# A change to a kernel

A Trainium2 kernel in raw Bass. Each change is traced through the code before it is run; then its result is given, and at the end why.

## The inputs

From the reference program:

~~~python
D_MODEL = 1024
BATCH = 1
SEQ = 256
DEPTH = 2
CHUNK = 64
CONV_CH = 512
CONV_WIDTH = 3
GLA_HEADS = 4
GLA_DK = 64
GLA_DV = 128
GLA_KW = GLA_HEADS * GLA_DK
GLA_VW = GLA_HEADS * GLA_DV
GATE_RANK = 16
GATE_NORMALIZER = 16.0
GATE_LOG_MIN = -1.0
MIX_WIDTH = CONV_CH + GLA_VW
IN_WIDTH = 3 * CONV_CH + 2 * GLA_KW + 2 * GLA_VW + GATE_RANK
IN_SPLITS = (
    CONV_CH,
    2 * CONV_CH,
    3 * CONV_CH,
    3 * CONV_CH + GLA_KW,
    3 * CONV_CH + 2 * GLA_KW,
    3 * CONV_CH + 2 * GLA_KW + GLA_VW,
    3 * CONV_CH + 2 * GLA_KW + 2 * GLA_VW,
)
D_FF = 2816
N_EXPERTS = 8
TOP_K = 2
D_FF_EXPERT = 2816
N_DENSE = (DEPTH + 1) // 2
N_MOE = DEPTH // 2
DEEPNORM_ALPHA = (2.0 * DEPTH) ** 0.25
DEEPNORM_BETA = (8.0 * DEPTH) ** -0.25
LN_EPS = 1e-5
RMS_EPS = 1e-6
N_A = DEPTH // 2
N_B = DEPTH - N_A
PLE_DIM = 256
FOX_HEADS = 16
FOX_HEAD_DIM = D_MODEL // FOX_HEADS
FOX_IN = 3 * D_MODEL + FOX_HEADS
FOX_GATE_BIAS = 3.0
MLA_HEADS = 16
QK_NOPE_DIM = 128
BLOCK_Q = 128
def setup_inputs(seed=0):
    out = dict(first_inputs(seed))
    for name, value in second_inputs(seed + 1).items():
        if name != "x":
            out[name + "_2"] = value
    return out
def setup_inputs(seed=0):
    import zlib
    import numpy as np
    out = dict(_drawn_inputs(seed))
    spreads = {}
    factors = {'gk_b': 8.0,
     'gla_norm_w': 5.828,
     'ple_b_gate_2': 8.0,
     'fox_b_f_2': 44.576,
     'mla_q_norm_2': 8.0,
     'kv_norm_2': 8.0}
    for name, (base, spread) in spreads.items():
        noise = np.random.default_rng([zlib.crc32(name.encode()), seed]).standard_normal(out[name].shape)
        drawn = base * np.exp(spread * noise) if base else spread * noise
        out[name] = __import__('jax').numpy.asarray(drawn.astype(out[name].dtype))
    for name, factor in factors.items():
        out[name] = (out[name] * factor).astype(out[name].dtype)
    return out
~~~

## The kernel

This version passes the check below. Parts that the changes do not touch are left out, as marked.

~~~python
from contextlib import ExitStack
from functools import partial
import numpy as np
import concourse.bass as bass
from concourse import mybir
F32 = mybir.dt.float32
F32R = mybir.dt.float32r
U32 = mybir.dt.uint32
ALU = mybir.AluOpType
ACT = mybir.ActivationFunctionType
AX = mybir.AxisListType
P = 128
S = 256
T = S // P
D = 1024
KD = D // P
# ... lines 17 to 34 left out
NU = FF // FU
# ... lines 36 to 49 left out
RW = 2
RD = 2
WSLOT = 4096
DSLOT = 2048
NEED_WIDE = 16
# ... lines 55 to 123 left out
    half = ROPE // 2
# ... lines 125 to 159 left out
        new.g, new.tg = self.g + e.get("g", 0), self.tg + e.get("tg", 0)
# ... lines 161 to 163 left out
        new.free, new.src = self.free + e.get("free", 0), self.src + e.get("src", 0)
        new.ln, new.lo = self.ln + e.get("ln", 0), self.lo + e.get("lo", 0)
        new.lin = self.lin + e.get("lin", 0)
        return new
def stages():
    plan = [("start", 0), ("ada", 0)]
    for l in range(DEPTH):
        plan += [("turned", l), ("modT", l), ("gla", l), ("trs8", "src"), ("out1", ("w_out", l)),
                 ("ln", ("mod", 2)), ("mod", 3), ("trs8", "src")]
        plan += [("ffn", "dense")] if l % 2 == 0 else [("router", 0), ("moe", 0)]
        plan += [("ln", ("mod", 5))]
        plan += [("adasum", l + 1)] if l + 1 < DEPTH else []
    for i in range(DEPTH):
        plan += [("trs8", "x")] + ([("kvdown", 0)] if i else []) + [("ffn", ("ffn1", i)), ("ln", ("half", 0))]
        plan += [("kvturn", 0), ("tr8", "x"), ("mla", 0), ("out2", ("mla", 0))] if i else \
                [("trs8", "x"), ("fox", 0), ("out1", ("fox", 0))]
# ... lines 180 to 186 stand in the diff
    tallies = [Tally()]
    for kind, _ in plan:
        tallies.append(tallies[-1].after(kind))
    steps = [(kind, arg, t, plan[max(i - 1, 0)][0]) for i, ((kind, arg), t) in enumerate(zip(plan, tallies))]
    def woven(i):
        kinds = [plan[j][0] if j < len(plan) else None for j in range(i, i + 4)]
        if kinds[0] == "ln" and kinds[1] == "trs8":
# ... lines 194 to 199 left out
    tied = {woven(i): i for i in range(len(plan)) if woven(i)}
# ... lines 201 to 204 left out
    def split_in_tail(i):
        return plan[i][0] == "ffn" and plan[i + 2][0] == "trs8" and plan[i + 3][0] in ("fox", "ple")
    def split_early(i):
        kind, _, n, _ = steps[i + 1 + (plan[i + 1][0] == "kvdown")]
        if kind in ("gla", "fox", "out1", "out2", "ple", "ffn"):
            return kind, n
        return None, None
    with ExitStack() as ctx:
        def sb(name, cols, dt=F32, rows=P):
            return ctx.enter_context(nc.sbuf_tensor(name, [rows, cols], dt))
        def sem(name):
            return ctx.enter_context(nc.semaphore(name))
        G = ctx.enter_context(nc.psum_tensor("G", [P, 2, 512], F32))
        TB = ctx.enter_context(nc.psum_tensor("TB", [P, 2, 512], F32))
        A = ctx.enter_context(nc.psum_tensor("A", [P, 4, 512], F32))
        wide = [sb(f"wide{i}", WSLOT) for i in range(RW)]
# ... lines 221 to 223 left out
        lnp = sb("ln_params", 2 * D)
# ... lines 225 to 238 left out
        BIG = 2 * 4096
        ARENA = BIG + 15360 + 768
        arena = sb("arena", ARENA)
        arena_at = nc.sbuf_base - 4 * ARENA
        def split_tensor(name, cols, at):
            return nc.alloc_sbuf_tensor_at(name, [P, cols], F32R, offset=at)
        uh = split_tensor("u_hi", KD * S, arena_at)
        ul = split_tensor("u_lo", KD * S, arena_at + 4 * 2048)
# ... lines 247 to 254 left out
        tail_hi = split_tensor("tail_hidden_hi", S, hbuf_at + 4 * T * FU)
        tail_lo = split_tensor("tail_hidden_lo", S, hbuf_at + 4 * (T * FU + S))
        piece_at = [arena_at + 4 * at for at in (*(BIG + 1024 * j for j in (6, 7, 8, 9, 10, 11, 12, 13, 2, 3, 4)), 6144)]
        w_hi = [split_tensor(f"w_hi{j}", 1024, piece_at[2 * j]) for j in range(6)]
        w_lo = [split_tensor(f"w_lo{j}", 1024, piece_at[2 * j + 1]) for j in range(6)]
        l_hi = [sb(f"l_hi{j}", 1024, F32R) for j in range(2)]
        l_lo = [sb(f"l_lo{j}", 1024, F32R) for j in range(2)]
# ... lines 262 to 264 left out
        kv_lo = [split_tensor("latent_w_lo0", 4 * KV_COLS, l_at + 4 * KD * KV_COLS),
                 split_tensor("latent_w_lo1", 4 * KV_COLS, arena_at + 4 * 6144)]
        gate_hi = split_tensor("gate_w_hi", 1024, arena_at + 4 * 4096)
        gate_lo = split_tensor("gate_w_lo", 1024, arena_at + 4 * 5120)
        def fox_tiles(p):
            return ([*zip(l_hi, l_lo)] + [(gate_hi, gate_lo), (o_hi[1], o_lo[1])])[p]
        def ple_tiles(p):
            return ([*zip(l_hi, l_lo)] + [(gate_hi, gate_lo), (w_hi[3], w_lo[3])]
# ... lines 273 to 278 stand in the diff
            if chunks == 2 and c == 0 and q >= 2:
                return w_hi[q], w_lo[q]
            return l_hi[q % 2], l_lo[q % 2]
        acc_cols = [nc.alloc_sbuf_tensor_at("ada_sums0", [P, ADA_COLS], F32, offset=l_at),
                    nc.alloc_sbuf_tensor_at("ada_sums1", [P, ADA_COLS], F32, offset=pack_at)]
        row_slot = [nc.alloc_sbuf_tensor_at("ada_row0", [P, ADA_COLS], F32, offset=l_at + 4 * ADA_COLS),
                    nc.alloc_sbuf_tensor_at("ada_row1", [P, ADA_COLS], F32, offset=arena_at + 4 * 4096)]
# ... lines 286 to 296 left out
        def area(at, *shape):
            size = 1
            for s in shape:
                size *= s
            v = arena[:, at:at + size]
            if len(shape) == 2:
                v = v.rearrange("p (a b) -> p a b", a=shape[0])
            if len(shape) == 3:
                v = v.rearrange("p (a b c) -> p a b c", a=shape[0], b=shape[1])
            return v
        uT = area(0, 16, S)
        src = area(4096, T, D)
# ... lines 309 to 316 left out
        gk = area(7680, T, KW)
        mod = area(BIG, 6, D)
        proj = area(BIG + 6144, T, 3088)
# ... lines 320 to 325 stand in the diff
        low_hi = split_tensor("gla_low_hi", KD * RANK, arena_at + 4 * (BIG + 14880))
        low_lo = split_tensor("gla_low_lo", KD * RANK, arena_at + 4 * (BIG + 15008))
        cqT = area(2048, 3, S)
        ckvT = area(BIG + 15360, 2, S)
        krT = area(BIG + 15872, S)
        moe_sum = area(BIG, T, D)
# ... lines 332 to 394 left out
        g_done = sem("g_done")
        g_read = sem("g_read")
        t_done = sem("t_done")
        t_evac = sem("t_evac")
        acc_done = sem("acc_done")
        acc_free = sem("acc_free")
        down_used = sem("down_used")
        act_ready = sem("act_ready")
# ... lines 403 to 407 left out
        wide_full = [sem(f"wide_full{i}") for i in range(RW)]
        wide_full2 = [sem(f"wide_full2_{i}") for i in range(RW)]
# ... lines 410 to 450 left out
        gla_y = sem("gla_half_ready")
        gla_z = sem("conv_terms_ready")
        gla_conv = sem("conv_sums")
        gla_conv_read = sem("conv_sums_read")
# ... lines 455 to 469 left out
        norm_folded = sem("norm_and_modulation_folded")
# ... lines 471 to 477 left out
        hi_ready = sem("hi_ready")
        lo_ready = sem("lo_ready")
# ... lines 480 to 511 left out
        lin_used = sem("lin_used")
        cond_ready = sem("cond_ready")
        ada_used = sem("ada_used")
        ada_rows_ready = sem("ada_rows_ready")
# ... lines 516 to 585 left out
        def _(sp):
# ... lines 587 to 595 left out
            def fill(view_k, kt, cols, freed_by):
                w = state_w["w"]
                dst = wide[w % RW][:, 0:kt * cols].rearrange("p (k c) -> p k c", k=kt)
# ... lines 599 to 613 left out
            def fill_ada(l):
# ... lines 615 to 625 left out
                if l == 0:
                    sp.dma_start(con[:, :], I["con"]).then_inc(s_con, 16)
                for i in range(2, 4):
                    fill_mini(l, i, 0, GROUP_0_DOWN[i], i - 1)
            def mixer_half(l, c, half, n):
                w = state_w["w"]
                v = kview(I["w_in"][l])[:, :, GLA_CHUNKS[c] * 512:(GLA_CHUNKS[c] + 1) * 512] if c < 6 else \
# ... lines 633 to 639 stand in the diff
                    state_w["w"] = w + 1
            def load_up(slot, gate, up, at):
                gv = wide[slot][:, :].rearrange("p (k h f) -> p k h f", k=KD, h=2)
                sp.dma_start(gv[:, :, 0], kview(gate)[:, :, bass.ds(at, FU)]).then_inc(wide_full[slot], 16)
                sp.dma_start(gv[:, :, 1], kview(up)[:, :, bass.ds(at, FU)]).then_inc(wide_full2[slot], 16)
# ... lines 645 to 647 left out
            for index, (kind, arg, n, _) in enumerate(steps):
# ... lines 649 to 701 left out
                elif kind == "moe":
                    gates, ups, dns = I["moe_w_gate"][0], I["moe_w_up"][0], I["moe_w_down"][0]
                    sp.wait_ge(ada_used, ADA_ROWS * DEPTH)
                    def load_piece(p, at):
                        what, e, u, q = PIECES[at]
                        dst, full, j, ring = raw_piece(n, at)
# ... lines 708 to 758 left out
        def _(pe):
# ... lines 760 to 772 left out
            def tok(t):
                return slice(t * P, (t + 1) * P)
# ... lines 775 to 784 left out
            def transposes(tg, blocks):
                open_t(tg)
                for b, block_in in enumerate(blocks):
                    last = nc.tensor.transpose(TB[:, tg % 2, b * P:(b + 1) * P], block_in, ident)
                return last.then_inc(t_done, 1)
# ... lines 790 to 828 left out
            uhv = uh[:, :].rearrange("p (k s) -> p k s", k=KD)
            ulv = ul[:, :].rearrange("p (k s) -> p k s", k=KD)
            hthv = hth[:, :].rearrange("p (f s) -> p f s", f=2)
            htlv = htl[:, :].rearrange("p (f s) -> p f s", f=2)
            def mm3(o, a_hi, a_lo, b_hi, b_lo, start, stop):
                mm(o, a_hi, b_hi, start, False)
                mm(o, a_hi, b_lo, False, False)
                return mm(o, a_lo, b_hi, False, stop)
            def keep_clock(count, bank, cols=512):
                for _ in range(count):
                    mm(bank[:, 0:cols], ident, con[:, 0:cols], True, True)
# ... lines 840 to 873 left out
            def out_product(n, chunks, act_hi, act_lo, kpp, out_of, banks=0, first=False):
                def piece(c, q, tiles):
                    if banks and c == 0:
                        pe.wait_ge(acc_free, n.free - banks + max(banks // 2 + (banks == 4), (kpp * (q + 1) - 1) // 4 + 1))
                    hi, lo = (v[:, :].rearrange("p (k c) -> p k c", k=kpp) for v in out_tiles(chunks, c, q))
                    for kk in range(kpp):
                        k = kpp * q + kk
                        for t in tiles:
                            last = mm3(out_of(c, t), act_hi[:, k, tok(t)], act_lo[:, k, tok(t)], hi[:, kk, :], lo[:, kk, :],
                                       k == 0, k == 4 * kpp - 1)
                    return last
                if first:
                    pe.wait_ge(lo_ready, n.lo + 1)
                    piece(0, 0, range(T)).then_inc(lin_used, 1)
                    return
                for c in range(chunks - 1):
                    for q in range(2 if chunks == 2 else 4):
                        if banks and (c, q) == (0, 0):
                            continue
                        pe.wait_ge(lo_ready, n.lo + 4 * c + q + 1)
                        piece(c, q, range(T)).then_inc(lin_used, 1)
                for t in range(T):
                    if chunks == 2:
                        for q in (2, 3):
                            pe.wait_ge(lo_ready, n.lo + q + 1)
                            last = piece(0, q, (t,))
                            if t:
                                last.then_inc(lin_used, 1)
                    for q in range(4):
# ... lines 903 to 908 stand in the diff
                if kind == "out1":
                    out_product(n, 2, uhv, ulv, 2, lambda c, b: A[:, 2 * b + c, :], banks=2, first=first)
                else:
                    out_product(n, 4, yh[:, :].rearrange("p (k s) -> p k s", k=2 * KD),
                                yl[:, :].rearrange("p (k s) -> p k s", k=2 * KD), 4,
                                lambda c, b: A[:, 2 * b + c // 2, (c % 2) * 256:(c % 2 + 1) * 256], banks=4, first=first)
            def fox_head(n, turn):
                def values(t, which, q):
                    if t == 0:
                        pe.wait_ge(*((lo_ready, n.lo + q + 1) if which == "weight_low" else (hi_ready, n.lo + q + 1)))
                    if q % 2 == 0:
                        if which == "low":
                            pe.wait_ge(t_evac, n.tg - 3 + 2 * t + q // 2)
# ... lines 922 to 1347 left out
            def run_all(n, i):
# ... lines 1349 to 1358 left out
                def down_product(e, u):
# ... lines 1360 to 1362 left out
                    for q in range(unit_chunks(u)):
                        at = PIECE_AT["down", e, u, q]
                        pe.wait_ge(lo_ready, i * PAIR + (n.lo + at + 1))
                        for t in range(T):
                            for half in range(2):
                                cols = slice(half * 512, half * 512 + 512)
                                rows = slice(q * S + t * P, q * S + t * P + P)
# ... lines 1370 to 1431 left out
            for index, (kind, arg, n, before) in enumerate(steps):
# ... lines 1433 to 1461 left out
                elif kind == "tr8":
                    if plan[index + 1][0] == "mla":
                        pe.wait_ge(t_evac, n.tg)
                        kv_up(n, 0)
                    fill = CLOCK_FILL.get(index, (0, 0, 0))
                    pe.wait_ge(g_read, n.g)
                    for t in range(T):
                        keep_clock(fill[t], G[:, 1, :])
                        pe.wait_ge(src_ready, n.src - T + t + 1)
# ... lines 1471 to 1495 stand in the diff
                    if n.g:
                        pe.wait_ge(g_read, n.g - behind_ple)
                    if late_half(index):
                        ple = plan[index + 1]
# ... lines 1500 to 1515 left out
                elif kind == "gla":
# ... lines 1517 to 1597 left out
                    def between(c, q):
# ... lines 1599 to 1624 left out
                            heads_out(0)
                        if p == 16:
                            heads_out(1)
                        if p == 20:
# ... lines 1629 to 1645 stand in the diff
                    pe.wait_ge(t_evac, n.tg)
                    pe.wait_ge(dve_ready, n.dve)
                    pe.wait_ge(g_read, n.g)
                    full = pe.value_load(crowded[0:1, 0:1], min_val=0, max_val=1)
                    with pe.If(full == 0):
                        run_packed(n)
                    with pe.Else():
                        pe.wait_ge(acc_free, n.free)
# ... lines 1654 to 1656 left out
                elif kind == "router":
                    pe.wait_ge(t_evac, n.tg)
# ... lines 1659 to 1765 left out
        def _(act):
# ... lines 1767 to 1769 left out
            def link(ins):
                step[0] += 1
                ins.then_inc(act_step, 1)
                act.wait_ge(act_step, step[0])
# ... lines 1774 to 1823 left out
            def rounder(n, past, third_free, by_tile=False):
                def piece(j, c, q):
                    if q < 4:
                        w = n.w + j
                        act.wait_ge(wide_full[w % RW], ring_count((c - j) + past, w, RW, NEED_WIDE))
                        act.wait_ge(wide_full2[w % RW], ring_count((c - j) + past, w, RW, NEED_WIDE))
                        raw = wide[w % RW][:, q * 1024:(q + 1) * 1024]
                        if q < 3:
                            act.wait_ge(up_used, (c + past) * 3 + (3 * n.d - 2 + q)) if j or n.d else None
                        else:
                            third_free(j, c)
                        if j == 0 and q < 2 and n.d:
                            act.wait_ge(down_used, past + n.d)
                        to = w_hi[q]
                    else:
                        d = n.d + j
                        act.wait_ge(down_full[d % RD], ring_count((c - j) + past, d, RD, 16))
                        raw = down[d % RD][:, (q - 4) * 1024:(q - 3) * 1024]
                        if by_tile and j == NU - 1:
                            act.wait_ge(up_used, 3 * (n.d + j) + (q - 4) + 1)
                            to = w_hi[q - 4]
                        else:
                            if n.d or j:
                                act.wait_ge(down_used if q == 5 else down0_used, (c + past) + n.d)
                            to = w_hi[q]
                    nc.scalar.activation(to[:, :], raw, ACT.Copy).then_inc(hi_ready, 1)
# ... lines 1850 to 1955 left out
            def run_dense(n, tail, late):
                piece = dense_rounder(n)
# ... lines 1958 to 1963 left out
                def turned_tile(t):
# ... lines 1965 to 1967 left out
                    to = tail_hi[:, :].rearrange("p (f s) -> p f s", f=2) if t else \
# ... lines 1969 to 2022 left out
            def ple_piece(n, p):
                w = n.w + p // 4
                act.wait_ge((wide_full2 if p % 4 > 1 else wide_full)[w % RW], NEED_WIDE * (w // RW + 1))
# ... lines 2026 to 2029 left out
                nc.scalar.activation(ple_tiles(p)[0][:, :], wide[w % RW][:, p % 4 * 1024:(p % 4 + 1) * 1024], ACT.Copy) \
                    .then_inc(hi_ready, 1)
            def fox_piece(n, p):
# ... lines 2033 to 2038 stand in the diff
                kind, _, m, _ = steps[index + 3]
                if kind == "ple":
                    return partial(ple_piece, m)
                return partial(fox_piece, m)
            for index, (kind, arg, n, before) in enumerate(steps):
                if kind == "start":
                    act.wait_ge(c_turned, 1)
                    nc.scalar.activation(condT, TB[:, 0, 0:KD], ACT.Silu).then_inc(cond_ready, 1)
                elif kind in ("ada", "adasum"):
                    act.wait_ge(s_low, 16 * (arg + 1))
                    nc.scalar.activation(low_hi[:, :], low_raw, ACT.Copy).then_inc(gla_low_hi, 1)
                elif kind == "modT":
                    for i in range(4):
                        act.wait_ge(mod_done, KD * arg + 2 * i + 2)
                        nc.scalar.activation(uh[:, 2 * i * S:(2 * i + 2) * S], flat(area(4096, KD, S)[:, 2 * i:2 * i + 2, :]),
                                             ACT.Copy).then_inc(mod_high, 1)
                    linear(split_early(index)[1], range(2))
                elif kind == "trs8":
                    next_kind, m = split_early(index)
                    if next_kind == "ffn":
                        if plan[index - 2][0] not in ("moe", "ple"):
                            for q in range(4):
# ... lines 2061 to 2067 stand in the diff
                        nc.scalar.activation(flat(pT), G[:, 1, :], ACT.Copy).then_inc(ple_turned_read, 1)
                    groups = 2
                    dst = uh[:, :].rearrange("p (k s) -> p k s", k=4 * groups)
# ... lines 2071 to 2084 stand in the diff
                        c, q = divmod(p, 4)
                        w = n.w + c
                        if q % 2 == 0:
                            act.wait_ge((wide_full2 if q else wide_full)[w % RW], NEED_WIDE * (w // RW + 1))
                        if chunks == 2:
                            if p >= 6:
                                act.wait_ge(lin_used, n.lin + p - 5)
                        elif c < chunks - 1:
                            act.wait_ge(lin_used, n.lin + p - 1)
                        elif q >= 2:
                            act.wait_ge(lin_used, n.lin + p - 3)
                        nc.scalar.activation(out_tiles(chunks, c, q)[0][:, :],
                                             wide[w % RW][:, q * 1024:(q + 1) * 1024], ACT.Copy).then_inc(hi_ready, 1)
# ... lines 2098 to 2106 left out
                elif kind == "gla":
# ... lines 2108 to 2126 left out
                    for p in range(2, 24):
# ... lines 2128 to 2136 left out
                        if p == 9:
                            for bank, dst in enumerate((gqT, gkT)):
                                act.wait_ge(gla_turned, 2 * arg + bank + 1)
                                nc.scalar.activation(flat(dst), A[:, bank, :], ACT.Copy).then_inc(gla_turns, 1)
                        if p == 17:
                            squares(0)
                        if p == 18:
                            squares(1)
                        if p == 21:
# ... lines 2146 to 2155 stand in the diff
                    act.wait_ge(dve_ready, n.dve)
                    full = act.value_load(crowded[0:1, 0:1], min_val=0, max_val=1)
                    next_piece = dense_rounder(steps[index + 3][2])
# ... lines 2159 to 2166 left out
                elif kind == "router":
                    act.wait_ge(src_ready, n.src)
# ... lines 2169 to 2237 left out
        def _(pool):
            def bc(row):
                return row.partition_broadcast(P)
            def load_ln(s):
                if s < 2 * DEPTH:
                    name = ("ln1", "ln2")[s % 2]
                    rows = I[f"{name}_g"][s // 2], I[f"{name}_b"][s // 2]
                elif s < 6 * DEPTH:
                    i, j = divmod(s - 2 * DEPTH, 4)
                    rows = I["ln_g_2"][i, j], I["ln_b_2"][i, j]
# ... lines 2248 to 2338 left out
        def _(dve):
            V = nc.vector
            step = [0]
            def link(ins):
                step[0] += 1
                ins.then_inc(dve_step, 1)
                dve.wait_ge(dve_step, step[0])
# ... lines 2346 to 2434 left out
            def resters(n, units, past, by_tile=False):
                def piece(j, c, q):
                    to = q
                    if q < 4:
                        raw = wide[(n.w + j) % RW][:, q * 1024:(q + 1) * 1024]
                        count = up_pieces(c, q)
                    else:
                        raw = down[(n.d + j) % RD][:, (q - 4) * 1024:(q - 3) * 1024]
                        count = down_pieces(c, q - 4, units)
                        if by_tile and j == units - 1:
                            to = q - 4
                    dve.wait_ge(hi_ready, past * 6 + count + n.lo)
                    V.tensor_tensor(w_lo[to][:, :], raw, w_hi[to][:, :].bitcast(F32), ALU.subtract).then_inc(lo_ready, 1)
# ... lines 2448 to 2475 left out
            def run_packed(n, next_rest, norm):
# ... lines 2477 to 2491 left out
                def add(p, e, t, bank):
# ... lines 2493 to 2620 left out
            def run_dense(n, tail, after_first, dense, late):
                piece = resters(n, NU, 0, True)
# ... lines 2623 to 2703 left out
            def fox_rest(n, p):
                hi, lo = fox_tiles(p)
                dve.wait_ge(hi_ready, n.lo + p + 1)
                V.tensor_tensor(lo[:, :], wide[n.w % RW][:, p * 1024:(p + 1) * 1024], hi[:, :].bitcast(F32), ALU.subtract) \
                    .then_inc(lo_ready, 1)
            def ple_rest(n, p):
                hi, lo = ple_tiles(p)
                dve.wait_ge(hi_ready, n.lo + p + 1)
                V.tensor_tensor(lo[:, :], wide[(n.w + p // 4) % RW][:, p % 4 * 1024:(p % 4 + 1) * 1024], hi[:, :].bitcast(F32),
                                ALU.subtract).then_inc(lo_ready, 1)
            def ple_gate(n, c, t):
                dve.wait_ge(g_done, n.g + 2 * c + t + 1)
                V.tensor_tensor(gt[:, t, c * 512:(c + 1) * 512], ple_bank(n, c, t), bgate[:, c * 512:(c + 1) * 512],
                                ALU.add).then_inc(g_read, 1)
            def lower_half(kind, n, i, groups, before=None):
# ... lines 2719 to 2724 stand in the diff
            def modulate_turned(l):
                dve.wait_ge(ada_turned, l + 1)
                rows = G[:, 1, :].rearrange("p (b g r) -> p g b r", b=4, g=4)[:, :, :, 0]
                V.tensor_copy(mod_cols[:, 0:2], rows[:, 0:2])
                V.tensor_scalar(mod_cols[:, 2:4], rows[:, 2:4], 1.0, None, ALU.add).then_inc(ada_cols, 1)
# ... lines 2730 to 2732 left out
                def times_plus(k):
                    V.tensor_scalar(whole[:, k, :].rearrange("p (t s) -> p t s", t=T),
                                    A[:, k // 4:4:2, k % 4 * P:(k % 4 + 1) * P],
                                    mod_cols[:, 2 + k // 4, k % 4:k % 4 + 1], mod_cols[:, k // 4, k % 4:k % 4 + 1],
                                    ALU.mult, ALU.add).then_inc(mod_done, 1)
# ... lines 2738 to 2746 left out
                    if i:
                        rest(i - 1)
                rest(3)
# ... lines 2750 to 2758 stand in the diff
                dve.wait_ge(norm_folded, 2 * (n.ln // 2 + 1))
                link(V.scalar_tensor_tensor(out=src[:, t, :], in0=x[:, t, :], scalar=mv[:, t, 0:1], in1=mod[:, row + 1, :],
                                            op0=ALU.subtract, op1=ALU.mult))
                dve.wait_ge(pool_ready, n.pool + t + 1)
                V.scalar_tensor_tensor(out=src[:, t, :], in0=src[:, t, :], scalar=rstd[:, t, 0:1], in1=mod[:, row, :],
                                       op0=ALU.mult, op1=ALU.add).then_inc(src_ready, 2)
# ... lines 2765 to 2796 left out
                V.tensor_scalar(ve[:, t, 0:1], mv[:, t, 1:2], (4.0 if arg[0] == "half" else 1.0) * LN_EPS, None,
                                ALU.add).then_inc(dve_ready, 1)
# ... lines 2799 to 2809 left out
                by_tile = before in ("out1", "out2")
# ... lines 2811 to 2872 left out
            for index, (kind, arg, n, before) in enumerate(steps):
# ... lines 2874 to 2887 left out
                elif kind == "gla":
# ... lines 2889 to 2947 left out
                    def between(c, q):
# ... lines 2949 to 2987 left out
                            normed(1)
                        if p == 22:
                            for t in range(T):
# ... lines 2991 to 2996 stand in the diff
                        if at == 2:
                            dve.wait_ge(g_read, n.g + 4 + b + 1)
                            zc = proj[:, b, C_C:C_C + CONV]
                            return V.tensor_tensor(zc, gla_bank(c, b), zc, ALU.mult)
                        if at == 5:
                            dve.wait_ge(gla_silu, T * arg + b + 1)
                            return V.tensor_copy(nmax[0:1, b:b + 1], dst[0:1, 0:1])
                        if at == 0:
                            dve.wait_ge(gla_conv_read, T * arg + b + 1)
                            return V.tensor_tensor(src[:, b, 0:CONV], gla_bank(c, b), dst, ALU.mult)
                        return V.tensor_copy(dst, gla_bank(c, b))
# ... lines 3008 to 3013 stand in the diff
                elif kind == "ln" and before == "moe":
                    pass
                elif kind == "ln" and woven(index):
                    woven_norm(index, arg, n, before)
                elif kind == "ln":
                    for t in range(T):
                        if before != "ffn":
                            dve.wait_ge(acc_done, n.acc - 1 + t)
                        residual(arg, n, before, t)
                        if t:
                            V.tensor_copy(nmax[0:1, 0:1], mv[0:1, 0, 0:1]).then_inc(acc_free, 1)
# ... lines 3025 to 3033 left out
                elif kind == "moe":
# ... lines 3035 to 3042 left out
                    with dve.Else():
# ... lines 3044 to 3047 left out
                            late_norm(1, part // 2, part % 2)
                        with dve.Fori(0, PAIRS) as i:
                            run_all(n, i)
# ... lines 3051 to 3057 stand in the diff
                        hi, lo = out_tiles(chunks, c, q)
                        dve.wait_ge(hi_ready, n.lo + p + 1)
                        V.tensor_tensor(lo[:, :], wide[(n.w + c) % RW][:, q * 1024:(q + 1) * 1024], hi[:, :].bitcast(F32),
# ... lines 3061 to 3067 stand in the diff
                                if before == "kvdown":
                                    early_rest(index, 1)
                            lower_half(kind, n, i, groups, before)
                        if before != "kvdown":
                            early_rest(index, 1)
                elif kind == "router":
# ... lines 3074 to 3080 left out
                    V.tensor_tensor(gap, top8[:, :, 1], top8[:, :, 0], ALU.subtract).then_inc(dve_ready, 1)
# ... lines 3082 to 3199 left out
~~~

## The check

Each version is built for the chip and then run in the instruction-level simulator with its race detector on. The run must end, and the outputs must be finite and agree with the reference within bounds. A version can fail by a data race, a semaphore race, a deadlock, NaN or inf, wrong values, a read of memory that it has not written, or a refusal by the build. The simulator fills memory that was never written with NaN and refuses most reads of bytes that still belong to an earlier tile.

## Change 1, to the kernel above

~~~diff
--- before.py
+++ after.py
@@ -180,7 +180,7 @@
         plan += [("ln", ("plain", 0)), ("trs8", "x"), ("ffn", ("ffn2", i)), ("ln", ("half", 0)),
                  ("trs8", "x"), ("ple", i), ("ln", ("gate", 0))]
     return plan
-CLOCK_FILL = {5: (3, 0, 2), 9: (0, 2, 0), 16: (3, 0, 2), 20: (2, 9, 0), 24: (3, 0, 0),
+CLOCK_FILL = {9: (0, 2, 0), 20: (2, 9, 0), 24: (3, 0, 0),
               27: (1, 1, 0), 31: (0, 0, 0), 34: (1, 0, 0), 37: (0, 1, 0), 46: (0, 0, 0), 49: (1, 0, 0)}
 def build(nc, I, out):
     plan = stages()
@@ -273,6 +273,12 @@
                     + [(w_hi[q], w_lo[q]) for q in range(4)])[p]
         o_hi = [split_tensor("out_hi0", 1024, arena_at + 4 * 6144), split_tensor("out_hi1", 1024, pack_at)]
         o_lo = [split_tensor("out_lo0", 1024, arena_at + 4 * 7168), split_tensor("out_lo1", 1024, pack_at + 4 * 1024)]
+        def mixer_out_tiles(c, q):
+            if c == 0 and q >= 2:
+                return w_hi[q], w_lo[q]
+            if c == 1 and q < 2:
+                return l_hi[q], l_lo[q]
+            return o_hi[q % 2], o_lo[q % 2]
         def out_tiles(chunks, c, q):
             if c == chunks - 1 and q < 2:
                 return o_hi[q], o_lo[q]
@@ -320,6 +326,9 @@
         convw = area(BIG + 12320, WIDTH, CONV)
         gnw = area(BIG + 13856, DV)
         glowT = area(BIG + 13984, S)
+        half_hi = split_tensor("gla_half_hi", 4 * S, arena_at + 4 * BIG)
+        half_lo = split_tensor("gla_half_lo", 4 * S, arena_at + 4 * (BIG + D))
+        halfhv, halflv = (v[:, :].rearrange("p (k s) -> p k s", k=4) for v in (half_hi, half_lo))
         gkw2 = area(BIG + 14240, KW)
         gkb = area(BIG + 14496, KW)
         low_raw = area(BIG + 14752, KD * RANK)
@@ -633,7 +642,8 @@
                     kview(I["w_out"][l])[:, :, (c - 6) * 512:(c - 5) * 512]
                 wait_slot(half)
                 rows = slice(4 * half, 4 * half + 4)
-                sp.dma_start(wide[w % RW][:, :].rearrange("p (k c) -> p k c", k=KD)[:, rows], v[:, rows]) \
+                from_rows = rows if c < 6 else slice(4 - 4 * half, 8 - 4 * half)
+                sp.dma_start(wide[w % RW][:, :].rearrange("p (k c) -> p k c", k=KD)[:, rows], v[:, from_rows]) \
                     .then_inc((wide_full, wide_full2)[half][w % RW], 16)
                 if half:
                     released.append((lo_ready, n.lo + 4 * c + 4))
@@ -903,6 +913,42 @@
                         if t == 0:
                             pe.wait_ge(lo_ready, n.lo + 4 * (chunks - 1) + q + 1)
                         last = piece(chunks - 1, q, (t,))
+                        if q == 3:
+                            last.then_inc(acc_done, 1)
+            def mixer_out(n, layer):
+                def piece(c, q, tiles):
+                    hi, lo = (v[:, :].rearrange("p (k c) -> p k c", k=2) for v in mixer_out_tiles(c, q))
+                    for kk in range(2):
+                        at = 2 * q + kk
+                        k = (at + 4) % KD
+                        for t in tiles:
+                            u = (halfhv, halflv) if at < 4 else (uhv, ulv)
+                            last = mm3(A[:, 2 * t + c, :], *(v[:, at % 4, tok(t)] for v in u), hi[:, kk, :], lo[:, kk, :],
+                                       at == 0, at == KD - 1)
+                    return last
+                pe.wait_ge(acc_free, n.free)
+                pe.wait_ge(gla_conv_read, T * (layer + 1))
+                pe.wait_ge(ada_rows_ready, 3 * layer + 2)
+                pe.wait_ge(t_evac, n.tg - T)
+                pe.wait_ge(lo_ready, n.lo + 1)
+                piece(0, 0, range(T)).then_inc(lin_used, 1)
+                for t in range(T):
+                    pe.wait_ge(g_read, n.g - 1 + t)
+                    transposes(n.tg - T + t, [src[:, t, tok(k)] for k in range(4)])
+                pe.wait_ge(lo_ready, n.lo + 2)
+                piece(0, 1, range(T)).then_inc(lin_used, 1)
+                pe.wait_ge(ada_rows_ready, 3 * layer + 3)
+                for t in range(T):
+                    pe.wait_ge(t_evac, n.tg - 1 + t)
+                    for q in (2, 3):
+                        pe.wait_ge(lo_ready, n.lo + q + 1)
+                        last = piece(0, q, (t,))
+                        if t:
+                            last.then_inc(lin_used, 1)
+                    for q in range(4):
+                        if t == 0:
+                            pe.wait_ge(lo_ready, n.lo + 4 + q + 1)
+                        last = piece(1, q, (t,))
                         if q == 3:
                             last.then_inc(acc_done, 1)
             def out_after(kind, n, first=False):
@@ -1471,25 +1517,14 @@
                         for j in range(2):
                             transposes(n.tg + 2 * t + j, [x[:, t, tok(4 * j + k)] for k in range(4)])
                 elif kind == "trs8":
-                    pe.wait_ge(t_evac, n.tg)
+                    if before != "gla":
+                        pe.wait_ge(t_evac, n.tg)
                     groups = 2
                     view = x if arg == "x" else src
                     first = n.src - (2 if before == "mod" and index in tied else 1)
                     second_half = None
                     fill = CLOCK_FILL.get(index, (0, 0, 0))
                     if before == "gla":
-                        layer = plan[index - 1][1]
-                        pe.wait_ge(g_read, n.g - 2)
-                        keep_clock(fill[0], TB[:, (n.tg + 1) % 2, :])
-                        for t in range(T):
-                            pe.wait_ge(gla_y, T * layer + t + 1)
-                            transposes(n.tg + t, [src[:, t, tok(4 + k)] for k in range(4)])
-                        for t in range(T):
-                            pe.wait_ge(g_read, n.g - 1 + t)
-                            transposes(n.tg + T + t, [src[:, t, tok(k)] for k in range(4)])
-                        pe.wait_ge(gla_conv_read, T * (layer + 1))
-                        pe.wait_ge(ada_rows_ready, 3 * layer + 3)
-                        keep_clock(fill[2], G[:, 1, :])
                         continue
                     spare = G[:, 1, :]
                     behind_ple = plan[index - 2][0] == "ple"
@@ -1629,17 +1664,21 @@
                             conv_sum(0)
                         if p == 21:
                             conv_sum(1)
+                        if p == 22:
+                            pe.wait_ge(g_read, n.g + 10)
+                            for t in range(T):
+                                pe.wait_ge(gla_y, T * arg + t + 1)
+                                transposes(n.tg + t, [src[:, t, tok(4 + k)] for k in range(4)])
                     if n.free:
                         pe.wait_ge(acc_free, n.free)
                     low_product()
                     linear(n, 6, uhv, ulv, 2, open_banks(n), gla_bank, g_done, True, between=between)
                 elif kind in ("out1", "out2"):
-                    pe.wait_ge(t_evac, n.tg)
                     if arg[0] != "w_out":
+                        pe.wait_ge(t_evac, n.tg)
                         out_after(kind, n)
                     else:
-                        pe.wait_ge(acc_free, n.free)
-                        out_product(n, 2, uhv, ulv, 2, lambda c, b: A[:, 2 * b + c, :])
+                        mixer_out(n, arg[1])
                 elif kind == "ffn":
                     run_dense(n, second_half, index == KV_AT + 1, late_order(index))
                 elif kind == "moe":
@@ -2033,6 +2072,18 @@
                 act.wait_ge((wide_full2 if p > 1 else wide_full)[n.w % RW], NEED_WIDE * (n.w // RW + 1))
                 nc.scalar.activation(fox_tiles(p)[0][:, :], wide[n.w % RW][:, p * 1024:(p + 1) * 1024], ACT.Copy) \
                     .then_inc(hi_ready, 1)
+            def mixer_out_piece(n, p):
+                c, q = divmod(p, 4)
+                w = n.w + c
+                act.wait_ge((wide_full2 if q > 1 else wide_full)[w % RW], NEED_WIDE * (w // RW + 1))
+                if p == 4:
+                    act.wait_ge(lin_used, n.lin)
+                if p == 5:
+                    act.wait_ge(g_done, n.g)
+                if p >= 6:
+                    act.wait_ge(lin_used, n.lin + p - 5)
+                nc.scalar.activation(mixer_out_tiles(c, q)[0][:, :], wide[w % RW][:, q * 1024:(q + 1) * 1024], ACT.Copy) \
+                    .then_inc(hi_ready, 1)
             def tail_piece(index):
                 if not split_in_tail(index):
                     return None
@@ -2061,7 +2112,7 @@
                                 if q == 2 and n.lin:
                                     act.wait_ge(lin_used, n.lin)
                                 dense_rounder(m)(0, 0, q)
-                    elif next_kind and not (index > 1 and split_in_tail(index - 2)):
+                    elif next_kind and before != "gla" and not (index > 1 and split_in_tail(index - 2)):
                         linear(m, range(2))
                     if next_kind == "ple":
                         act.wait_ge(ple_turned, plan[index + 1][1] + 1)
@@ -2071,14 +2122,21 @@
                     for i in range(T * groups):
                         t, j = turn_order(i, groups, before)
                         act.wait_ge(t_done, n.tg + i + 1)
-                        nc.scalar.activation(dst[:, 4 * j:4 * j + 4, t * P:(t + 1) * P],
+                        to = halfhv if before == "gla" and i < T else dst[:, 4 * j:4 * j + 4]
+                        nc.scalar.activation(to[:, :, t * P:(t + 1) * P],
                                              TB[:, (n.tg + i) % 2, :].rearrange("p (k s) -> p k s", k=4), ACT.Copy) \
                             .then_inc(act_ready, 1)
+                        if before == "gla" and i == 1:
+                            mixer_out_piece(m, 4)
+                            mixer_out_piece(m, 5)
                         if plan[index + 1][0] == "kvdown" and i == 1:
                             act.wait_ge(g_done, n.g)
                             for q in range(4):
                                 dense_rounder(m)(0, 0, q)
                             latent_squares(0)
+                elif kind == "out1" and arg[0] == "w_out":
+                    for p in (6, 7):
+                        mixer_out_piece(n, p)
                 elif kind in ("out1", "out2"):
                     chunks = 2 if kind == "out1" else 4
                     for p in range(2, 4 * chunks):
@@ -2146,10 +2204,15 @@
                             for t in range(T):
                                 act.wait_ge(g_done, n.g + 8 + t + 1)
                                 nc.scalar.activation(proj[:, t, C_G:C_G + VW], gla_bank(4, t), ACT.Silu).then_inc(gla_silu, 1)
-                    act.wait_ge(g_done, n.g + 12)
                     if arg == 0:
                         act.wait_ge(s_rout, 16)
                         nc.scalar.activation(rout_hi[:, :], routw[:, :], ACT.Copy).then_inc(rout_hi_ready, 1)
+                    out = steps[index + 2][2]
+                    mixer_out_piece(out, 0)
+                    mixer_out_piece(out, 1)
+                    act.wait_ge(gla_conv_read, T * (arg + 1))
+                    mixer_out_piece(out, 2)
+                    mixer_out_piece(out, 3)
                 elif kind == "ffn":
                     run_dense(n, tail_piece(index), late_order(index))
                 elif kind == "moe":
@@ -2719,6 +2782,9 @@
                 hi, lo = (v[:, :].rearrange("p (k s) -> p k s", k=4 * groups) for v in (uh, ul))
                 t, j = turn_order(i, groups, before)
                 at = (slice(None), slice(4 * j, 4 * j + 4), slice(t * P, (t + 1) * P))
+                if before == "gla" and i < T:
+                    hi, lo = halfhv, halflv
+                    at = (slice(None), slice(None), slice(t * P, (t + 1) * P))
                 dve.wait_ge(act_ready, n.act + i + 1)
                 V.tensor_tensor(lo[at], TB[:, (n.tg + i) % 2, :].rearrange("p (k s) -> p k s", k=4),
                                 hi[at].bitcast(F32), ALU.subtract).then_inc(t_evac, 1)
@@ -2750,9 +2816,9 @@
             def fold(n):
                 dve.wait_ge(s_ln, 32 * (n.ln + 1))
                 dve.wait_ge(rows_in, 32 * (2 * (n.ln // 2) + 2))
-                link(V.scalar_tensor_tensor(out=mod[:, 0, :], in0=mod[:, 4, :], scalar=1.0, in1=lnp[:, D:2 * D],
+                link(V.scalar_tensor_tensor(out=area(D, D), in0=mod[:, 4, :], scalar=1.0, in1=lnp[:, D:2 * D],
                                             op0=ALU.add, op1=ALU.mult))
-                V.tensor_tensor(mod[:, 3, :], mod[:, 3, :], mod[:, 0, :], ALU.add).then_inc(norm_folded, 1)
+                V.tensor_tensor(mod[:, 3, :], mod[:, 3, :], area(D, D), ALU.add).then_inc(norm_folded, 1)
                 V.scalar_tensor_tensor(out=mod[:, 4, :], in0=mod[:, 4, :], scalar=1.0, in1=lnp[:, 0:D],
                                        op0=ALU.add, op1=ALU.mult).then_inc(norm_folded, 1)
             def folded(n, t, row):
@@ -2991,6 +3057,18 @@
                                 y = src[:, t, CONV:CONV + VW]
                                 dve.wait_ge(gla_normed, T * arg + t + 1)
                                 V.tensor_tensor(y, y, proj[:, t, C_G:C_G + VW], ALU.mult).then_inc(gla_y, 1)
+                        if p == 24:
+                            for at in range(4):
+                                out_rest(at)
+                            for i in range(T):
+                                lower_half("trs8", steps[index + 1][2], i, 2, "gla")
+                    def out_rest(p):
+                        out = steps[index + 2][2]
+                        c, q = divmod(p, 4)
+                        hi, lo = mixer_out_tiles(c, q)
+                        dve.wait_ge(hi_ready, out.lo + p + 1)
+                        V.tensor_tensor(lo[:, :], wide[(out.w + c) % RW][:, q * 1024:(q + 1) * 1024], hi[:, :].bitcast(F32),
+                                        ALU.subtract).then_inc(lo_ready, 1)
                     def read_out(c, b):
                         at = GLA_CHUNKS[c]
                         dst = proj[:, b, at * 512:(at + 1) * 512]
@@ -3008,6 +3086,13 @@
                     linear(n, 6, read_out, between=between)
                     if arg == 0:
                         sum_rows(arg, 2, A[:, 3, :])
+                    for at in (4, 5):
+                        out_rest(at)
+                    for i in range(T, 2 * T):
+                        lower_half("trs8", steps[index + 1][2], i, 2, "gla")
+                    for at in (6, 7):
+                        out_rest(at)
+                    if arg == 0:
                         dve.wait_ge(rout_hi_ready, 1)
                         V.tensor_tensor(rout_lo[:, :], routw[:, :], rout_hi[:, :].bitcast(F32), ALU.subtract) \
                             .then_inc(rout_lo_ready, 1)
@@ -3051,7 +3136,7 @@
                         for q in range(4):
                             next_rest(0, 0, q)
                         norm(lambda t: None)
-                elif kind in ("out1", "out2"):
+                elif kind in ("out1", "out2") and arg[0] != "w_out":
                     chunks = 2 if kind == "out1" else 4
                     for p in range(2, 4 * chunks):
                         c, q = divmod(p, 4)
@@ -3061,7 +3146,7 @@
                                         ALU.subtract).then_inc(lo_ready, 1)
                 elif kind == "trs8":
                     groups = 2
-                    if index not in tied:
+                    if index not in tied and before != "gla":
                         for i in range(T * groups):
                             if i == (0 if before == "kvdown" else groups):
                                 early_rest(index, 0)
~~~

### Trace

1. Hunks in order.
 - `CLOCK_FILL` loses keys 5 and 16.
 - `mixer_out_tiles` maps c0q0,q1 to `o_hi/o_lo[0,1]`, c0q2,q3 to `w_hi/w_lo[2,3]`, c1q0,q1 to `l_hi/l_lo[0,1]`, and c1q2,q3 to `o_hi/o_lo[0,1]`.
 - `half_hi` and `half_lo` are placed at BIG and BIG+1024.
 - SP `mixer_half` swaps the row halves of w_out.
 - PE gets `mixer_out`; `trs8` after gla issues nothing; gla issues two transposes at p==22; the w_out out1 drops its leading `t_evac` wait.
 - ACT gets `mixer_out_piece`, with pieces 0-3 at the end of gla, 4-5 in trs8, and 6-7 in out1. The `g_done n.g + 12` wait goes.
 - DVE `lower_half` can target the half tiles, `fold` scratch moves to `area(D, D)`, and the rests and lower halves move into gla.

2. Weight rows. For w_out, `from_rows` is 4..8 for half 0 and 0..4 for half 1. Slot pieces q0,q1 therefore hold k4..7, and q2,q3 hold k0..3. `mixer_out` uses `halfhv` for at 0..3. The p==22 transposes take `src[:, t, tok(4 + k)]`, which is k4..7. For at 4..7, `uhv[:, at % 4]` meets the transposes of `tok(k)`, k0..3. The product pairs correctly. The accumulation flags start at at==0 and stop at at==7, once per bank `A[:, 2 * t + c]`, so each chain owns its bank.

3. Are the tile shapes legal? A half tile is 4*256 = 1024 columns, viewed as 4 by 256. ACT writes `to[:, :, t*P:(t+1)*P]`, 4 by 128, from a TB bank of 512 columns. DVE has one PSUM input there and one SBUF input. All matmul operands are F32R and the output is 512 fp32, one bank. Legal.

4. Transpose counters. In gla, t=0,1 use `n.tg + t`; ACT waits `n.tg + i + 1` with the trs8 tally. In `mixer_out`, `n.tg - T + t` gives trs8 tg+2 and tg+3. The total stays four. Whether gla itself adds to tg is in left-out lines. `g_read n.g + 10` in gla equals the removed trs8 wait `n.g - 2`, so the TB banks are released as far as that wait says. ACT and DVE increment `act_ready` and `t_evac` four times as before.

5. Does the new order deadlock?
 - PE p==22 waits for both `gla_y`. DVE makes them at its p==22; ACT silu is at p==21, waiting on chunk 4 only.
 - ACT ends gla with pieces 0-3, needing slot 6, released by lo_ready 20, and `gla_conv_read`.
 - DVE p==24 rests pieces 0..3, then waits act_ready 1,2. ACT gives these after t_done 1,2, already issued by PE at p 22.
 - ACT piece 4 needs the first half of slot 7, released by lo_ready 22, and `lin_used n.lin`; piece 5 needs `g_done n.g`. PE finishes chunk 5 without waiting for them.
 - DVE reads chunk 5, rests 4,5, then needs act_ready 3,4. PE supplies transposes 3,4 after `lo_ready n.lo + 1`, t_evac of the first two, and `g_read n.g - 1 + t`.
 - The rests of 6,7 need lin_used +1,+2; PE increments the first before transposes 3,4 and the second after them, waiting only on lo_ready +2.
 No cycle appears. That DVE's p reaches 24 depends on the left-out start of `between`; index 4c+q+1 would reach it.

6. Reuse of the output tiles. PE increments lin_used at (0,0), (0,1), (0,2) for t=1, and (0,3) for t=1: four, as `out_product` did. ACT p=6 waits `n.lin + 1`, so `o_hi[0]` is free; p=7 waits `n.lin + 2`, so `o_hi[1]` is free. DVE writes their lows after hi_ready, which inherits that wait. `l_hi[0]` at p=4 waits for all counted gla uses, and `l_hi[1]` waits for the last group. Those close.

7. A banks. PE waits `acc_free`, `gla_conv_read`, `ada_rows_ready 3 * layer + 2`, and first-half t_evac before banks 0 and 2. The wait for +3 comes before any c=1 write, hence before bank 3. The remaining reads of chunk 5 are in the gla banks, whose exact place is left out. Transposes 3,4 wait for each chunk 5 read.

8. Does `fold` scratch strike a live operand? `area(D, D)` is arena 1024..2047, which is `uh` k4..7. The new out product reads only `uh` k0..3, columns 0..1023, so this half is idle after the gla projection. A fold placed after DVE's read of chunk 5 is ordered behind those matmuls. The call site is left out. The `link` keeps the read after the scratch write. The old scratch, mod row 0, is now `half_hi` and would have been overwritten, so the move fits.

9. Are mod rows 0 and 1 idle? Modulation before gla uses `mod_cols`, while fold uses rows 3,4, and the gate is row 2. The moe sum over the same bytes is consumed by an ln before the next layer. No printed line reads rows 0 or 1 in gla. The left-out areas could.

10. Early writes to `w_hi[2]` and `w_hi[3]`. `w_hi[2]` starts at BIG+10240; proj token tile 1 starts at BIG+9232, so it covers columns 1008..2031. `w_lo[2]` covers 2032..3055. `w_hi[3]` covers 3056..3087 and most of convw. Chunk 0, columns 0..511, still needed by `read_out`, is untouched. `w_lo[2]` is written by DVE at p==24, after its gate multiply at p==22. Gate columns would reach 3071, so ACT's `w_hi[3]` meets the last 16. It is guarded by `act.wait_ge(gla_conv_read, T * (arg + 1))`. That wait covers PE's conv sums and hence convw and the conv terms. Whether the increment also follows the DVE gate multiply is in left-out lines; this stays the least closed access, though no printed line shows the reverse order.

11. Early `o_hi[0]` at 6144 and `o_lo[0]` over gk. ACT reaches it after its p=23 copy, which comes late behind PE's head work at p 16. DVE writes `o_lo[0]` only at p==24. The heads' results have been normalised by then. The w_out pieces do not run twice: ACT trs8 skips `linear(m, range(2))`, and DVE skips its early rests for before gla.

12. Weighing. The arithmetic, counters, tile recycling and cross-engine order agree on every printed line. The riskiest new access is ACT writing `w_hi[3]` over proj and convw; the line that is to close it is the `gla_conv_read` wait. The forecast is a pass, with a data race there as the main alternative.

Verdict before the run: it passes the check (chance of passing: 66 in 100).

### Result

The version passed the check. It also gave the right result on a Trainium2 chip.

## Why change 1 passed

A near version failed with a data race:

~~~text
RaceCondition: Single-core race (core 0)
WRITE(u_hi_49) without proper synchronization with prior op READ(u_hi_49) which is PE instruction #484, but this WRITE is only synchronized with PE instructions through #478.
Prior Instruction I-2400 :  PE Matmult out=[dt.float32@G_set:[[1024, 128], [1, 512]]] in=[dt.float32r@l_lo1_set:[[1024, 128], [1, 512]], dt.float32r@u_hi_49_set+1536:[[2048, 128], [1, 128]]] start_tensor_calc=False stop_tensor_calc=False tile_size=(128, 128) tile_position=(0, 0) 
[cut]
~~~

From that version to this one:

~~~diff
--- before.py
+++ after.py
@@ -327,4 +327,7 @@
         gnw = area(BIG + 13856, DV)
         glowT = area(BIG + 13984, S)
+        half_hi = split_tensor("gla_half_hi", 4 * S, arena_at + 4 * BIG)
+        half_lo = split_tensor("gla_half_lo", 4 * S, arena_at + 4 * (BIG + D))
+        halfhv, halflv = (v[:, :].rearrange("p (k s) -> p k s", k=4) for v in (half_hi, half_lo))
         gkw2 = area(BIG + 14240, KW)
         gkb = area(BIG + 14496, KW)
@@ -920,5 +923,6 @@
                         k = (at + 4) % KD
                         for t in tiles:
-                            last = mm3(A[:, 2 * t + c, :], uhv[:, k, tok(t)], ulv[:, k, tok(t)], hi[:, kk, :], lo[:, kk, :],
+                            u = (halfhv, halflv) if at < 4 else (uhv, ulv)
+                            last = mm3(A[:, 2 * t + c, :], *(v[:, at % 4, tok(t)] for v in u), hi[:, kk, :], lo[:, kk, :],
                                        at == 0, at == KD - 1)
                     return last
@@ -2119,5 +2123,6 @@
                         t, j = turn_order(i, groups, before)
                         act.wait_ge(t_done, n.tg + i + 1)
-                        nc.scalar.activation(dst[:, 4 * j:4 * j + 4, t * P:(t + 1) * P],
+                        to = halfhv if before == "gla" and i < T else dst[:, 4 * j:4 * j + 4]
+                        nc.scalar.activation(to[:, :, t * P:(t + 1) * P],
                                              TB[:, (n.tg + i) % 2, :].rearrange("p (k s) -> p k s", k=4), ACT.Copy) \
                             .then_inc(act_ready, 1)
@@ -2778,4 +2783,7 @@
                 t, j = turn_order(i, groups, before)
                 at = (slice(None), slice(4 * j, 4 * j + 4), slice(t * P, (t + 1) * P))
+                if before == "gla" and i < T:
+                    hi, lo = halfhv, halflv
+                    at = (slice(None), slice(None), slice(t * P, (t + 1) * P))
                 dve.wait_ge(act_ready, n.act + i + 1)
                 V.tensor_tensor(lo[at], TB[:, (n.tg + i) % 2, :].rearrange("p (k s) -> p k s", k=4),
@@ -2809,7 +2817,7 @@
                 dve.wait_ge(s_ln, 32 * (n.ln + 1))
                 dve.wait_ge(rows_in, 32 * (2 * (n.ln // 2) + 2))
-                link(V.scalar_tensor_tensor(out=mod[:, 0, :], in0=mod[:, 4, :], scalar=1.0, in1=lnp[:, D:2 * D],
+                link(V.scalar_tensor_tensor(out=area(D, D), in0=mod[:, 4, :], scalar=1.0, in1=lnp[:, D:2 * D],
                                             op0=ALU.add, op1=ALU.mult))
-                V.tensor_tensor(mod[:, 3, :], mod[:, 3, :], mod[:, 0, :], ALU.add).then_inc(norm_folded, 1)
+                V.tensor_tensor(mod[:, 3, :], mod[:, 3, :], area(D, D), ALU.add).then_inc(norm_folded, 1)
                 V.scalar_tensor_tensor(out=mod[:, 4, :], in0=mod[:, 4, :], scalar=1.0, in1=lnp[:, 0:D],
                                        op0=ALU.add, op1=ALU.mult).then_inc(norm_folded, 1)
~~~

The weak place is the early transposition. At `p == 22` PE issues `transposes(n.tg + t, ...)` while `linear(n, 6, uhv, ulv, ...)` still has matmuls of the last chunk to issue. The change also drops ACT's `act.wait_ge(g_done, n.g + 12)`, which stood before its copies in the old kernel. ACT's `t_done` wait covers only the transposes and the PE work before them.

In the near version the first two copies went to `dst[:, 4 * j:4 * j + 4]` in `u_hi`. The message names that conflict: a write of `u_hi_49` synchronized only through PE #478, against the read in PE #484. That matmul pairs `l_lo1` with `u_hi` at +1536. If the offset is in elements, this is k=6, the first slice of a q=3 piece. The message as cut does not name the writer, but the only write to `u_hi` that the lines between the two versions redirect is ACT's copy.

Here `to = halfhv if before == "gla" and i < T else ...` sends those copies to `half_hi`, over mod row 0. `lower_half` writes their low parts to `half_lo`, over row 1, `mixer_out` reads both tiles, and `fold` moves its scratch off row 0. The later copies into `u_hi` follow `mixer_out_piece(m, 5)`, whose `act.wait_ge(g_done, n.g)` covers the projection, and transposes that PE issues after it. The deciding rule, from the message and the code, is that a semaphore orders only work up to its increment.

The trace in hindsight. The forecast was right, but the trace only partly closed the real risk. Step 4 counted the transposes and never asked whether their copies overlap chunk 5's reads of `uh`. Steps 2 and 3 recorded the separate half tiles, and steps 8 and 9 checked the space and the moved scratch. Step 12 ranked `w_hi[3]` first instead.

Step 11's "DVE writes `o_lo[0]` only at p==24" holds for the first write alone: `out_rest(6)` writes it again, since `mixer_out_tiles(1, 2)` gives `o_hi[0], o_lo[0]`. Steps 5 and 6 had covered that later write.

Steps 4, 5, 7, 8, 9 and 10 rested partly on left-out lines. The pass settles, for the checker, the doubts about the gate multiply before `w_hi[3]` and about mod rows 0 and 1. The chip run showed only a right result.

To carry over. When a transposition moves ahead of the last matmuls of a product, check that its copies do not land in an operand those matmuls still read, because the transposes' semaphore does not cover later PE instructions.
